# A change to a kernel

A Trainium2 kernel in Tile. Each change is traced through the code before it is run; then its result is given, and at the end why.

## The inputs

From the reference program:

~~~python
D_MODEL = 2048
BATCH = 1
SEQ = 512
DEPTH = 1
GRID_W = 64
MIX_DIM = D_MODEL
CONV_DIM = MIX_DIM // 2
NA_HEADS = 16
NA_HEAD_DIM = 64
NA_DIM = NA_HEADS * NA_HEAD_DIM
CONV_K = 31
WIN_H = 8
WIN_W = 16
IN_COLS = 2 * CONV_DIM + 3 * NA_DIM
D_FF = 5632
FFN_K = 3
EPS = 1e-6
kernel_name = "hybrid_conformer_conv_natten_convffn"
_drawn_inputs = setup_inputs
def setup_inputs(seed: int = 0) -> dict:
    key = jax.random.key(seed)
    ks = jax.random.split(key, 18)
    L = DEPTH
    def nrm(k, shape, scale):
        return jax.random.normal(k, shape, jnp.float32) * scale
    return {
        "x": nrm(ks[0], (BATCH, SEQ, D_MODEL), 1.0),
        "attn_norm_g": 1.0 + nrm(ks[1], (L, D_MODEL), 0.02),
        "w_in": nrm(ks[2], (L, D_MODEL, IN_COLS), D_MODEL ** -0.5),
        "conv_dw_w": nrm(ks[3], (L, CONV_K, CONV_DIM), CONV_K ** -0.5),
        "conv_dw_b": nrm(ks[4], (L, CONV_DIM), 0.02),
        "conv_ln_g": 1.0 + nrm(ks[5], (L, CONV_DIM), 0.02),
        "conv_ln_b": nrm(ks[6], (L, CONV_DIM), 0.02),
        "rpb": nrm(ks[7], (L, NA_HEADS, 2 * WIN_H - 1, 2 * WIN_W - 1), 0.1),
        "conv_out_g": 1.0 + nrm(ks[8], (L, CONV_DIM), 0.02),
        "na_out_g": 1.0 + nrm(ks[9], (L, NA_DIM), 0.02),
        "w_out": nrm(ks[10], (L, MIX_DIM, D_MODEL), MIX_DIM ** -0.5),
        "ffn_norm_g": 1.0 + nrm(ks[11], (L, D_MODEL), 0.02),
        "w_up": nrm(ks[12], (L, D_MODEL, 2 * D_FF), D_MODEL ** -0.5),
        "ffn_dw_w": nrm(ks[13], (L, FFN_K, 2 * D_FF), FFN_K ** -0.5),
        "ffn_dw_b": nrm(ks[14], (L, 2 * D_FF), 0.02),
        "w_down": nrm(ks[15], (L, D_FF, D_MODEL), D_FF ** -0.5),
        "final_norm_g": 1.0 + nrm(ks[16], (D_MODEL,), 0.02),
    }
def setup_inputs(seed=0):
    import zlib
    import numpy as np
    out = dict(_drawn_inputs(seed))
    spreads = {}
    factors = {'conv_dw_b': 2.711,
     'conv_ln_g': 4.234,
     'conv_ln_b': 4.912,
     'conv_out_g': 5.575,
     'na_out_g': 5.259,
     'ffn_norm_g': 5.03,
     'ffn_dw_b': 5.051,
     'final_norm_g': 2.902}
    for name, (base, spread) in spreads.items():
        noise = np.random.default_rng([zlib.crc32(name.encode()), seed]).standard_normal(out[name].shape)
        drawn = base * np.exp(spread * noise) if base else spread * noise
        out[name] = __import__('jax').numpy.asarray(drawn.astype(out[name].dtype))
    for name, factor in factors.items():
        out[name] = (out[name] * factor).astype(out[name].dtype)
    return out
~~~

## The kernel

This version passes the check below.

~~~python
from contextlib import ExitStack, contextmanager
import numpy as np
import concourse.bass as bass
import concourse.tile as tile
from concourse import mybir
from concourse.masks import make_identity
from concourse._compat import with_exitstack
F32 = mybir.dt.float32
F32R = mybir.dt.float32r
AF = mybir.ActivationFunctionType
ALU = mybir.AluOpType
AX = mybir.AxisListType
P = 128
D = 2048
S = 512
GW = 64
CONV = 1024
HEADS = 16
DH = 64
NA = 1024
CK = 31
WH = 8
WW = 16
FF = 5632
EPS = 1e-6
KD = D // P
NC_ = CONV // P
NP_ = HEADS // 2
NF = FF // P
U = 8
PAD = CK // 2
KW = 32
BLK = 16
NB = GW // BLK
KC0 = [0, 8, 24, 32]
H = S // 2
CH = 4
NCH = NF // CH
NT = 79
NR = 9
NEG = -1.0e30
ORDER = "aaaqqaqaaaqqaqqq"
NORM_AT = 5
PCOLS = [("g1", KD), ("dww", NC_ * CK), ("dwb", NC_), ("lng", NC_), ("lnb", NC_), ("cog", NC_),
         ("nag", NC_), ("g2", KD), ("fww", 2 * NF * 3), ("fwb", 2 * NF), ("g3", KD)]
POFF = {}
_o = 0
for _n, _w in PCOLS:
    POFF[_n] = _o
    _o += _w
NPAR = _o
@with_exitstack
def layer(ctx: ExitStack, tc: tile.TileContext, xT, w_in, w_out, w_up, w_down, par, tab, out):
    nc = tc.nc
    consts = ctx.enter_context(tc.tile_pool(name="consts", bufs=1))
    wpool = ctx.enter_context(tc.tile_pool(name="w", bufs=3))
    tp = ctx.enter_context(tc.tile_pool(name="t", bufs=NT))
    sm = ctx.enter_context(tc.tile_pool(name="sm", bufs=2))
    dram = ctx.enter_context(tc.tile_pool(name="dram", bufs=1, space=bass.MemoryType.DRAM))
    psm = ctx.enter_context(tc.tile_pool(name="psm", bufs=3, space=bass.MemoryType.PSUM))
    psa = ctx.enter_context(tc.tile_pool(name="psa", bufs=1, space=bass.MemoryType.PSUM))
    @contextmanager
    def shifted(by):
        at = tc.cur_priority
        tc.cur_priority = max(at + by, 0)
        yield
        tc.cur_priority = at + (tc.cur_priority - max(at + by, 0))
    def t2(name, dt=F32):
        return tp.tile([P, S], dt, tag="t2k", name=name)
    def t4(shape, name):
        return wpool.tile(shape, F32, tag="raw", name=name, bufs=NR)
    prm = consts.tile([P, NPAR], F32, name="prm")
    nc.sync.dma_start(prm, par)
    def pc(name, i):
        o = POFF[name] + i
        return prm[:, o:o + 1]
    ones = consts.tile([P, P], F32, name="ones")
    nc.vector.memset(ones, 1.0)
    ident = consts.tile([P, P], F32, name="ident")
    make_identity(nc, ident)
    def raw_unit(src, n):
        raw = t4([P, U * P], "raw")
        return raw, nc.sync.dma_start(raw[:, :n], src)
    def parts(raw, n):
        hi = wpool.tile([P, U * P], F32R, tag="whi", name="whi")
        lo = wpool.tile([P, U * P], F32R, tag="wlo", name="wlo")
        i = nc.scalar.activation(hi[:, :n], raw[:, :n], AF.Copy)
        j = nc.vector.tensor_sub(lo[:, :n], raw[:, :n], hi[:, :n].bitcast(F32))
        return hi, lo, i, j
    def unit(src, n):
        return parts(raw_unit(src, n)[0], n)[:2]
    def mm3(ps, w, wk, mh, ml, start, stop):
        hi, lo = w[:2]
        a = slice(wk * P, (wk + 1) * P)
        nc.tensor.matmul(ps, hi[:, a], mh, start=start, stop=False)
        nc.tensor.matmul(ps, hi[:, a], ml, start=False, stop=False)
        return nc.tensor.matmul(ps, lo[:, a], mh, start=False, stop=stop)
    steps = []
    def tick(behind):
        while steps:
            try:
                with tc.issue_after(behind.ins):
                    next(steps[0])
                return
            except StopIteration:
                steps.pop(0)
    def split(src, g, name):
        h, l = t2(name + "h", F32R), t2(name + "l", F32R)
        nc.scalar.activation(h, src, AF.Copy, scale=g)
        nc.vector.scalar_tensor_tensor(l, src, g, h.bitcast(F32), op0=ALU.mult, op1=ALU.subtract)
        return h, l
    def sum_sq(acc, src, first, to=slice(0, S)):
        if first:
            nc.scalar.activation(acc, src, AF.Square)
        else:
            q = t2("sq")[:, to]
            nc.scalar.activation(q, src, AF.Square)
            nc.vector.tensor_add(acc, acc, q)
    def rsqrt_steps(acc, n, name, to=slice(0, S), keep=True):
        m = (to.stop - to.start) // P
        ps = psa.tile([P, 2, S], F32, tag="sc", name="st")[:, 0]
        for i in range(m):
            nc.tensor.matmul(ps[:, i:i + 1], acc[:, to.start + i * P:to.start + (i + 1) * P], ones[:, 0:1],
                             start=True, stop=True)
        v, r, y = (sm.tile([P, S // P], F32, tag="rs" + c, name="rs" + c)[:, :m] for c in "vry")
        nc.vector.tensor_scalar(v, ps[:, :m], 1.0 / n, EPS, op0=ALU.mult, op1=ALU.add)
        nc.scalar.activation(r, v, AF.Sqrt)
        nc.vector.reciprocal(r, r)
        nc.vector.tensor_mul(y, v, r)
        nc.vector.tensor_mul(y, y, r)
        nc.vector.tensor_scalar(y, y, -0.5, 1.5, op0=ALU.mult, op1=ALU.add)
        nc.vector.tensor_mul(y, y, r)
        dg = t2("dg")
        for i in range(m):
            nc.vector.tensor_scalar(dg[:, i * P:(i + 1) * P], ident, y[:, i:i + 1], None, op0=ALU.mult)
        yield
        ps = psa.tile([P, 2, S], F32, tag="sc", name="st")[:, 0]
        nc.tensor.matmul(ps[:, :m * P], ones, dg[:, :m * P], start=True, stop=True)
        if not keep:
            return ps[:, :m * P]
        res = t2(name)
        nc.scalar.activation(res[:, to], ps[:, :m * P], AF.Copy)
        return res
    def rsqrt_of(*a, **k):
        g = rsqrt_steps(*a, **k)
        while True:
            try:
                next(g)
            except StopIteration as e:
                return e.value
    xs, x1, early = [], [], []
    acc1 = t2("acc1")
    pin = tc.keep_in_program_order
    first = [w_in[n, :, u * U * P:(u + 1) * U * P] for u in range(KD // U) for n in (NC_, 0)]
    for k in range(KD):
        x1.append(t2("x"))
        last = pin(nc.sync.dma_start(x1[k], xT[k]))
        h, l = t2("xh", F32R), t2("xl", F32R)
        pin(nc.scalar.activation(h, x1[k], AF.Copy, scale=pc("g1", k)))
        pin(nc.vector.scalar_tensor_tensor(l, x1[k], pc("g1", k), h.bitcast(F32), op0=ALU.mult, op1=ALU.subtract))
        xs.append((h, l))
        if k in (0, 2, 6, 15):
            raw, i = raw_unit(first[len(early)], U * P)
            pin(i)
            w = parts(raw, U * P)
            pin(w[2])
            pin(w[3])
            early.append(w[:2])
    early = [early[0], early[2], early[1], early[3]]
    rstd, late = [], []
    def stats1():
        for k in range(KD):
            sum_sq(acc1, x1[k], k == 0)
        for _ in range(3):
            yield
        rstd.append((yield from rsqrt_steps(acc1, D, "rstd1")))
    steps.append(stats1())
    def project(n):
        ps = psm.tile([P, S], F32, tag="mm", name="pj")
        for u in range(KD // U):
            w = early.pop(0) if early else unit(w_in[n, :, u * U * P:(u + 1) * U * P], U * P)
            for k in range(U):
                kk = u * U + k
                m = mm3(ps, w, k, xs[kk][0], xs[kk][1], kk == 0, kk == KD - 1)
            tick(m)
            while late:
                late.pop()()
        return ps
    ys, ypair = [], []
    def glu(i):
        pg, pv = project(NC_ + i), project(i)
        late.append(lambda: gated(i, pg, pv))
    def gated(i, pg, pv):
        g = t2("gate")
        nc.vector.tensor_mul(g, pg, rstd[0])
        nc.scalar.activation(g, g, AF.Sigmoid)
        nc.vector.tensor_mul(g, g, rstd[0])
        h = t2("ch")
        nc.vector.tensor_mul(h, pv, g)
        with shifted(600):
            if i % 2 == 0:
                ypair.append(t4([P, 2, S], "y"))
            y = ypair[-1][:, i % 2]
            o = POFF["dww"] + i * CK
            nc.vector.tensor_scalar(y, h, prm[:, o + PAD:o + PAD + 1], pc("dwb", i), op0=ALU.mult, op1=ALU.add)
            for j in range(CK):
                if j != PAD:
                    a, b = max(PAD - j, 0), S + min(PAD - j, 0)
                    nc.vector.scalar_tensor_tensor(y[:, a:b], h[:, a + j - PAD:b + j - PAD], prm[:, o + j:o + j + 1],
                                                   y[:, a:b], op0=ALU.mult, op1=ALU.add)
            ys.append(y)
    def group_a():
        acc = t2("acc")
        nc.vector.tensor_add(acc, ys[0], ys[1])
        for i in range(2, NC_):
            nc.vector.tensor_add(acc, acc, ys[i])
        ps = psa.tile([P, 2, S], F32, tag="sc", name="st")[:, 0]
        nc.tensor.matmul(ps, ones, acc, start=True, stop=True)
        mu = t2("mu")
        nc.vector.tensor_scalar(mu, ps, 1.0 / CONV, None, op0=ALU.mult)
        acc = t2("acc")
        for i in range(NC_):
            nc.vector.tensor_sub(ys[i], ys[i], mu)
            sum_sq(acc, ys[i], i == 0)
        r = rsqrt_of(acc, CONV, "rln")
        acc = t2("acc")
        for i in range(NC_):
            nc.vector.tensor_mul(ys[i], ys[i], r)
            nc.scalar.activation(ys[i], ys[i], AF.Silu, scale=pc("lng", i), bias=pc("lnb", i))
            sum_sq(acc, ys[i], i == 0)
        r = rsqrt_of(acc, CONV, "ra")
        for i in range(NC_):
            nc.vector.tensor_mul(ys[i], ys[i], r)
    aos = []
    acc_na = t2("accna")
    def grid(t, c0, w):
        return t.rearrange("p (r c) -> p r c", c=GW)[:, :, c0:c0 + w]
    def qkv(p):
        got = []
        for j, nm in enumerate("qkv"):
            ps = project(2 * NC_ + j * NP_ + p)
            if nm == "q":
                t = t2(nm)
                by = "p (r b c) -> p r b c"
                nc.vector.tensor_mul(t.rearrange("p (b r c) -> p r b c", b=NB, r=WH),
                                     ps.rearrange(by, b=NB, r=WH), rstd[0].rearrange(by, b=NB, r=WH))
            elif nm == "k":
                t = t2(nm)
                nc.vector.tensor_mul(t, ps, rstd[0])
            else:
                t = [t2("vw").rearrange("p (b k) -> p b k", b=2) for _ in range(NB // 2)]
                for b in range(NB):
                    nc.vector.tensor_mul(t[b // 2][:, b % 2].rearrange("p (r c) -> p r c", c=KW), grid(ps, KC0[b], KW),
                                         grid(rstd[0], KC0[b], KW))
            got.append(t)
        return got
    def attend(p, q, k, v):
        hps = [slice(j * DH, (j + 1) * DH) for j in range(2)]
        vt = []
        for half in range(2):
            ps = psa.tile([P, 4, P], F32, tag="tr", name="trv", bufs=2)
            for c in range(4):
                nc.tensor.transpose(ps[:, c, :], v[half][:, c // 2, c % 2 * P:(c % 2 + 1) * P], ident)
            t = t2("vt").rearrange("p (c k) -> p c k", c=4)
            nc.scalar.activation(t, ps, AF.Copy)
            vt.append(t)
        po = psa.tile([P, S], F32, tag="po", name="po")
        soft = []
        def scores(b0):
            both = psa.tile([P, 2, 2, 2 * P], F32, tag="sc", name="sc")
            for i in range(2):
                b = b0 + i
                for j, hp in enumerate(hps):
                    m = nc.tensor.matmul(both[:, j, i, :], q[hp, b * P:(b + 1) * P], grid(k, KC0[b], KW)[hp],
                                         start=True, stop=True)
                    if i or j:
                        pin(m)
            for j in range(2):
                tb = t2("tab").rearrange("p (i k) -> p i k", i=2)
                i = nc.sync.dma_start(tb, tab[2 * p + j][:, b0 // 2:b0 // 2 + 2])
                if p == 0:
                    pin(i)
                s = t2("s").rearrange("p (i k) -> p i k", i=2)
                nc.vector.scalar_tensor_tensor(s, both[:, j], DH ** -0.5, tb, op0=ALU.mult, op1=ALU.add)
                nm = sm.tile([P, 2], F32, tag="nm", name="nm")
                nc.vector.tensor_reduce(nm, s, axis=AX.X, op=ALU.max, negate=True)
                su = sm.tile([P, 2], F32, tag="su", name="su")
                for i in range(2):
                    nc.scalar.activation(s[:, i], s[:, i], AF.Exp, bias=nm[:, i:i + 1], accum_out=su[:, i:i + 1])
                nc.vector.reciprocal(su, su)
                for i in range(2):
                    nc.scalar.activation(s[:, i], s[:, i], AF.Copy, scale=su[:, i:i + 1])
                soft.append(s)
        pts = []
        def turn():
            pts.clear()
            for j in range(2):
                s = soft.pop(0)
                ps = psa.tile([P, 4, P], F32, tag="tr", name="trp", bufs=2)
                for i in range(2):
                    for ch in range(2):
                        m = nc.tensor.transpose(ps[:, 2 * i + ch, :], s[:, i, ch * P:(ch + 1) * P], ident)
                        if i or j or ch:
                            pin(m)
                pt = t2("pt").rearrange("p (c k) -> p c k", c=4)
                nc.scalar.activation(pt, ps, AF.Copy)
                pts.append(pt)
        def values(b0):
            for i in range(2):
                b = b0 + i
                for ch in range(2):
                    for j in (1, 0):
                        hp = hps[j]
                        m = nc.tensor.matmul(grid(po, b * BLK, BLK)[hp], vt[b // 2][:, 2 * (b % 2) + ch, hp],
                                             pts[j][:, 2 * i + ch, :], start=(ch == 0), stop=(ch == 1))
                        if (i, ch, j) != (0, 0, 1):
                            pin(m)
        yield
        scores(0)
        yield
        yield
        scores(2)
        turn()
        yield
        values(0)
        yield
        turn()
        yield
        values(2)
        ao = t2("ao")
        nc.scalar.activation(ao, po, AF.Copy)
        aos.append(ao)
        sum_sq(acc_na, ao, p == 0)
        yield
    p, n = -1, 0
    for step in ORDER:
        if step == "a":
            if n < 2:
                with tc.issue_after(last.ins):
                    glu(n)
            else:
                glu(n)
            n += 1
            continue
        p += 1
        steps.append(attend(p, *qkv(p)))
        if p == NORM_AT:
            with shifted(50):
                group_a()
    x2 = []
    for d in range(KD):
        xk = t2("x2")
        nc.sync.dma_start(xk, xT[d])
        x2.append(xk)
    def out_half(half, m, after=None):
        for d in range(KD):
            w = unit(w_out[half, d], U * P)
            ps = psm.tile([P, S], F32, tag="mm", name="po2")
            for k in range(U):
                i = mm3(ps, w, k, m[k][0], m[k][1], k == 0, k == U - 1)
            nc.vector.tensor_add(x2[d], x2[d], ps)
            tick(i)
            if after:
                after(d)
    ma = [split(ys[i], pc("cog", i), "ma") for i in range(NC_)]
    mb = []
    def norm_b():
        r = yield from rsqrt_steps(acc_na, NA, "rna")
        for i in range(NP_):
            nc.vector.tensor_mul(aos[i], aos[i], r)
            mb.append(split(aos[i], pc("nag", i), "mb"))
    steps.append(norm_b())
    out_half(0, ma)
    assert not steps
    acc2 = t2("acc2")
    xd = [dram.tile([P, S], F32, name=f"x2d{d}") for d in range(KD)]
    comb = [[] for _ in range(7)]
    def halves(src, c):
        t = t2("xc", F32R)
        nc.scalar.activation(t[:, :H], src, AF.Copy)
        nc.vector.tensor_sub(t[:, H:], src, t[:, :H].bitcast(F32))
        comb[c].append((t[:, :H], t[:, H:]))
    def after(d):
        nc.sync.dma_start(xd[d], x2[d])
        sum_sq(acc2, x2[d], d == 0)
        if d % 2 == 0:
            return
        b = []
        for i in (d - 1, d):
            t = t2("b")
            nc.scalar.activation(t, x2[i], AF.Copy, scale=pc("g2", i))
            b += [t[:, :H], t[:, H:]]
        b11, b12, b21, b22 = b
        t = t2("t")
        t1, t2_ = t[:, :H], t[:, H:]
        nc.vector.tensor_sub(t1, b11, b12)
        nc.vector.scalar_tensor_tensor(t2_, b22, -1.0, t1, op0=ALU.mult, op1=ALU.subtract)
        t = t2("t")
        t3, t4_ = t[:, :H], t[:, H:]
        nc.vector.tensor_sub(t3, b22, b12)
        nc.vector.scalar_tensor_tensor(t4_, t2_, -1.0, b21, op0=ALU.mult, op1=ALU.subtract)
        for c, f in enumerate((b11, t1, t2_, b21, t3, b22, t4_)):
            halves(f, c)
    out_half(1, mb, after)
    rstd2 = []
    def stats2():
        rstd2.append((yield from rsqrt_steps(acc2, D, "rstd2")))
    steps.append(stats2())
    def up(f):
        a11, a21, a22, a12 = (raw_unit(w_up[f, q], U * P)[0] for q in range(4))
        def product(c, w):
            w = parts(w, U * P)
            ps = (psa.tile([P, S], F32, tag="po", name="pu") if c == 6 else
                  psm.tile([P, S], F32, tag="mm", name="pu"))[:, :H]
            for k in range(U):
                m = mm3(ps, w, k, *comb[c][k], k == 0, k == U - 1)
            tick(m)
            return ps
        add = nc.vector.tensor_add
        uu, vv = t2("u"), t2("v")
        u, t, u2 = uu[:, :H], uu[:, H:], vv[:, :H]
        g, v = t2("g"), t2("vl")
        nc.scalar.activation(u, product(0, a11), AF.Copy)
        s_ = t4([P, U * P], "ws")
        add(s_, a21, a22)
        nc.scalar.activation(t, product(1, s_), AF.Copy)
        add(s_, s_, a11)
        add(u2, u, product(2, s_))
        add(t, t, u2)
        add(g[:, :H], u, product(3, a12))
        add(a21, a21, a11)
        ps = product(4, a21)
        add(u2, u2, ps)
        add(v[:, H:], t, ps)
        add(s_, s_, a12)
        add(g[:, H:], t, product(5, s_))
        add(v[:, :H], u2, product(6, a22))
        return g, v
    def conv3(a, n):
        y = t2("uy")
        o = POFF["fww"] + 3 * n
        nc.scalar.activation(y, a, AF.Identity, scale=prm[:, o + 1:o + 2], bias=pc("fwb", n))
        nc.vector.scalar_tensor_tensor(y[:, 1:], a[:, :S - 1], prm[:, o:o + 1], y[:, 1:], op0=ALU.mult, op1=ALU.add)
        nc.vector.scalar_tensor_tensor(y[:, :S - 1], a[:, 1:], prm[:, o + 2:o + 3], y[:, :S - 1],
                                       op0=ALU.mult, op1=ALU.add)
        return y
    def hidden(f):
        g, v = up(f)
        nc.vector.tensor_mul(g, g, rstd2[0])
        nc.vector.scalar_tensor_tensor(v, v, -1.0, rstd2[0], op0=ALU.mult, op1=ALU.mult)
        g, v = conv3(g, f), conv3(v, NF + f)
        nc.scalar.activation(g, g, AF.Silu)
        nc.vector.tensor_mul(g, g, v)
        return g
    def in_two(g):
        h, l = t2("hh", F32R), t2("hl", F32R)
        nc.scalar.activation(h, g, AF.Copy)
        nc.vector.tensor_sub(l, g, h.bitcast(F32))
        return h, l
    def down(f0, hs, ds):
        n = len(hs)
        for d0 in range(ds.start, ds.stop, U // n):
            w = unit(w_down[:, (f0 * KD + d0 * n) * P:(f0 * KD + d0 * n + U) * P], U * P)
            for d in range(d0, d0 + U // n):
                ps = psa.tile([P, S], F32, tag="tr", name="pd", bufs=2)
                for k in range(n):
                    mm3(ps, w, (d - d0) * n + k, *hs[k], k == 0, k == n - 1)
                t = t2("pdc")
                nc.scalar.activation(t, ps, AF.Copy)
                nc.gpsimd.dma_start(xd[d], t, accum_op=ALU.add)
    pend = None
    for c in range(NCH):
        hs = []
        for i in range(CH):
            hs.append(hidden(c * CH + i))
            at = [0, 4, 8, 12, 16] if c < NCH - 1 else [0, 0, 4, 8, 16]
            if pend is not None:
                down(*pend, slice(at[i], at[i + 1]))
        pend = (c * CH, [in_two(h) for h in hs])
    f0, hs = pend
    n = CH
    x2 = []
    for d in range(KD):
        xk = t2("x2")
        nc.sync.dma_start(xk, xd[d])
        x2.append(xk)
    ws = []
    for d0 in range(0, KD, 2):
        raw, _ = raw_unit(w_down[:, (f0 * KD + d0 * n) * P:(f0 * KD + (d0 + 2) * n) * P], 2 * n * P)
        for i in range(2):
            h, l = t2("dh", F32R), t2("dl", F32R)
            o = slice(i * n * P, (i + 1) * n * P)
            nc.scalar.activation(h, raw[:, o], AF.Copy)
            nc.vector.tensor_sub(l, raw[:, o], h.bitcast(F32))
            ws.append((h, l))
    def finish(d, r, to):
        nc.vector.scalar_tensor_tensor(x2[d][:, to], x2[d][:, to], pc("g3", d), r, op0=ALU.mult, op1=ALU.mult)
        nc.sync.dma_start(out[d, :, to], x2[d][:, to])
    done = None
    for t0 in range(0, S, S // 2):
        to = slice(t0, t0 + S // 2)
        acc3 = t2("acc3")
        for d in range(KD):
            ps = psm.tile([P, S], F32, tag="mm", name="pd")[:, to]
            for k in range(n):
                mm3(ps, ws[d], k, hs[k][0][:, to], hs[k][1][:, to], k == 0, k == n - 1)
            nc.vector.tensor_add(x2[d][:, to], x2[d][:, to], ps)
            sum_sq(acc3[:, to], x2[d][:, to], d == 0, to=to)
            if done is not None:
                finish(d, *done)
        done = (rsqrt_of(acc3, D, "rstd3", to=to, keep=False), to)
    for d in range(KD):
        finish(d, *done)
def _cols(a):
    return np.asarray(a).reshape(-1, P).T
def _units(w):
    k, n = w.shape
    return w.reshape(k // P, P, n // P, P).transpose(2, 1, 0, 3).reshape(n // P, P, k)
def kernel(**inputs):
    import concourse.bacc as bacc
    from concourse.bass_utils import run_bass_kernel_spmd
    a = {n: np.asarray(v) for n, v in inputs.items()}
    xT = np.ascontiguousarray(a["x"][0].T).reshape(KD, P, S)
    w_in = np.ascontiguousarray(_units(a["w_in"][0]))
    wo = a["w_out"][0]
    w_out = np.stack([_units(wo[:CONV]), _units(wo[CONV:])])
    w_up = _units(a["w_up"][0])
    wd = a["w_down"][0]
    w_down = np.concatenate([_units(wd[f * P:(f + CH) * P]).transpose(1, 0, 2).reshape(P, -1)
                             for f in range(0, NF, CH)], axis=1)
    wu = w_up.reshape(2, NF, P, KD // 2, 2, P).transpose(1, 0, 4, 2, 3, 5).reshape(NF, 4, P, U * P)
    w_up = np.ascontiguousarray(wu[:, [0, 2, 3, 1]])
    par = np.concatenate([
        _cols(a["attn_norm_g"][0]),
        a["conv_dw_w"][0].T.reshape(NC_, P, CK).transpose(1, 0, 2).reshape(P, -1),
        _cols(a["conv_dw_b"][0]), _cols(a["conv_ln_g"][0]), _cols(a["conv_ln_b"][0]),
        _cols(a["conv_out_g"][0]), _cols(a["na_out_g"][0]), _cols(a["ffn_norm_g"][0]),
        a["ffn_dw_w"][0].T.reshape(2 * NF, P, 3).transpose(1, 0, 2).reshape(P, -1),
        _cols(a["ffn_dw_b"][0]), _cols(a["final_norm_g"])], axis=1)
    rpb = a["rpb"][0]
    qr, qc = np.divmod(np.arange(P), BLK)
    kr, kc = np.divmod(np.arange(2 * P), KW)
    tab = np.full((HEADS, 3, P, 2 * P), NEG, rpb.dtype)
    for kind, b in ((0, 0), (1, 1), (2, 3)):
        c = b * BLK + qc[:, None]
        k = KC0[b] + kc[None, :]
        start = np.clip(c - WW // 2, 0, GW - WW)
        q_, k_ = np.nonzero((k >= start) & (k < start + WW))
        tab[:, kind, q_, k_] = rpb[:, kr[k_] - qr[q_] + WH - 1, (k - c)[q_, k_] + WW - 1]
    tab = np.ascontiguousarray(tab.transpose(0, 2, 1, 3))
    arrays = {"xT": xT, "w_in": w_in, "w_out": w_out, "w_up": w_up, "w_down": w_down,
              "par": np.ascontiguousarray(par), "tab": tab}
    nc = bacc.Bacc("TRN2", target_bir_lowering=False, num_devices=1, dynamic_dma_scratch_size=1024)
    args = [nc.dram_tensor(f"in_{n}", v.shape, mybir.dt.from_np(v.dtype), kind="ExternalInput").ap()
            for n, v in arrays.items()]
    out = nc.dram_tensor("out_T", (KD, P, S), F32, kind="ExternalOutput").ap()
    with tile.TileContext(nc) as tc:
        layer(tc, *args, out)
    r = run_bass_kernel_spmd(nc, [{f"in_{n}": v for n, v in arrays.items()}], core_ids=[0])
    return np.asarray(r.results[0]["out_T"]).reshape(D, S).T[None]
~~~

## The check

Each version is built for the chip and then run in the instruction-level simulator with its race detector on. The run must end, and the outputs must be finite and agree with the reference within bounds. A version can fail by a data race, a semaphore race, a deadlock, NaN or inf, wrong values, a read of memory that it has not written, or a refusal by the build. The simulator fills memory that was never written with NaN and refuses most reads of bytes that still belong to an earlier tile. Tile gives a tile its slot at its first write; tiles of one tag take their slots in the order in which the code first writes them, while other ready work may be reordered; a deadlock over slots is found when the kernel is built. The race detector takes semaphore waits and drains, with what follows from them, as order. Queue order serves between TensorE's matmuls and transposes, except in the row-tile case below; on another engine it does not order a compute instruction's write after an earlier compute instruction's read, whatever the distance. It also counts as data races, when nothing orders them, two engines on one PSUM bank and 32-partition quadrant, reads included; two matmuls from different row tiles of one tiling mode into one bank and quadrant; and two Pool instructions in which different Q7 cores both read or both write the same 16 partitions, the cores being counted from each operand's start partition. A wait on an engine's compute instruction covers its earlier compute instructions. Most reads of SBUF or PSUM bytes last written under another tensor's name are refused, padding included.

## Change 1, to the kernel above

~~~diff
--- before.py
+++ after.py
@@ -38,9 +38,11 @@
 NCH = NF // CH
 NT = 79
 NR = 9
+AHEAD = 2
 NEG = -1.0e30
 ORDER = "aaaqqaqaaaqqaqqq"
 NORM_AT = 5
+RA_AFTER = 5
 PCOLS = [("g1", KD), ("dww", NC_ * CK), ("dwb", NC_), ("lng", NC_), ("lnb", NC_), ("cog", NC_),
          ("nag", NC_), ("g2", KD), ("fww", 2 * NF * 3), ("fwb", 2 * NF), ("g3", KD)]
 POFF = {}
@@ -95,15 +97,24 @@
         nc.tensor.matmul(ps, hi[:, a], mh, start=start, stop=False)
         nc.tensor.matmul(ps, hi[:, a], ml, start=False, stop=False)
         return nc.tensor.matmul(ps, lo[:, a], mh, start=False, stop=stop)
-    steps = []
+    steps, asteps = [], []
     def tick(behind):
-        while steps:
-            try:
-                with tc.issue_after(behind.ins):
-                    next(steps[0])
-                return
-            except StopIteration:
-                steps.pop(0)
+        for todo in (steps, asteps):
+            while todo:
+                try:
+                    with tc.issue_after(behind.ins):
+                        next(todo[0])
+                    break
+                except StopIteration:
+                    todo.pop(0)
+    plan, made = [], []
+    def weights():
+        at = weights.at
+        weights.at += 1
+        while len(made) < min(at + 1 + AHEAD, len(plan)):
+            made.append(plan[len(made)]())
+        return made[at]
+    weights.at = 0
     def split(src, g, name):
         h, l = t2(name + "h", F32R), t2(name + "l", F32R)
         nc.scalar.activation(h, src, AF.Copy, scale=g)
@@ -166,7 +177,18 @@
             pin(w[2])
             pin(w[3])
             early.append(w[:2])
-    early = [early[0], early[2], early[1], early[3]]
+    for i in (0, 2, 1, 3):
+        plan.append(lambda i=i: early[i])
+    a_, q_ = iter(range(NC_)), iter(range(NP_))
+    for step in ORDER:
+        i = next(a_ if step == "a" else q_)
+        for n in ((NC_ + i, i) if step == "a" else (2 * NC_ + j * NP_ + i for j in range(3))):
+            for u in range(KD // U):
+                plan.append(lambda n=n, u=u: unit(w_in[n, :, u * U * P:(u + 1) * U * P], U * P))
+    del plan[4:8]
+    for half in range(2):
+        for d in range(KD):
+            plan.append(lambda half=half, d=d: unit(w_out[half, d], U * P))
     rstd, late = [], []
     def stats1():
         for k in range(KD):
@@ -178,7 +200,7 @@
     def project(n):
         ps = psm.tile([P, S], F32, tag="mm", name="pj")
         for u in range(KD // U):
-            w = early.pop(0) if early else unit(w_in[n, :, u * U * P:(u + 1) * U * P], U * P)
+            w = weights()
             for k in range(U):
                 kk = u * U + k
                 m = mm3(ps, w, k, xs[kk][0], xs[kk][1], kk == 0, kk == KD - 1)
@@ -209,11 +231,15 @@
                     nc.vector.scalar_tensor_tensor(y[:, a:b], h[:, a + j - PAD:b + j - PAD], prm[:, o + j:o + j + 1],
                                                    y[:, a:b], op0=ALU.mult, op1=ALU.add)
             ys.append(y)
+    ma, ra = [], []
     def group_a():
+        yield
+        yield
         acc = t2("acc")
         nc.vector.tensor_add(acc, ys[0], ys[1])
         for i in range(2, NC_):
             nc.vector.tensor_add(acc, acc, ys[i])
+        yield
         ps = psa.tile([P, 2, S], F32, tag="sc", name="st")[:, 0]
         nc.tensor.matmul(ps, ones, acc, start=True, stop=True)
         mu = t2("mu")
@@ -222,15 +248,19 @@
         for i in range(NC_):
             nc.vector.tensor_sub(ys[i], ys[i], mu)
             sum_sq(acc, ys[i], i == 0)
-        r = rsqrt_of(acc, CONV, "rln")
+        yield
+        yield
+        r = yield from rsqrt_steps(acc, CONV, "rln")
         acc = t2("acc")
         for i in range(NC_):
             nc.vector.tensor_mul(ys[i], ys[i], r)
             nc.scalar.activation(ys[i], ys[i], AF.Silu, scale=pc("lng", i), bias=pc("lnb", i))
+            ma.append(split(ys[i], pc("cog", i), "ma"))
+        for i in range(NC_):
             sum_sq(acc, ys[i], i == 0)
-        r = rsqrt_of(acc, CONV, "ra")
-        for i in range(NC_):
-            nc.vector.tensor_mul(ys[i], ys[i], r)
+        for _ in range(RA_AFTER):
+            yield
+        ra.append((yield from rsqrt_steps(acc, CONV, "ra")))
     aos = []
     acc_na = t2("accna")
     def grid(t, c0, w):
@@ -345,33 +375,37 @@
         p += 1
         steps.append(attend(p, *qkv(p)))
         if p == NORM_AT:
-            with shifted(50):
-                group_a()
+            asteps.append(group_a())
     x2 = []
     for d in range(KD):
         xk = t2("x2")
         nc.sync.dma_start(xk, xT[d])
         x2.append(xk)
-    def out_half(half, m, after=None):
+    def out_half(m, read):
         for d in range(KD):
-            w = unit(w_out[half, d], U * P)
+            w = weights()
             ps = psm.tile([P, S], F32, tag="mm", name="po2")
             for k in range(U):
                 i = mm3(ps, w, k, m[k][0], m[k][1], k == 0, k == U - 1)
-            nc.vector.tensor_add(x2[d], x2[d], ps)
             tick(i)
-            if after:
-                after(d)
-    ma = [split(ys[i], pc("cog", i), "ma") for i in range(NC_)]
-    mb = []
+            read(d, ps)
+    mb, wait = [], []
     def norm_b():
         r = yield from rsqrt_steps(acc_na, NA, "rna")
         for i in range(NP_):
             nc.vector.tensor_mul(aos[i], aos[i], r)
             mb.append(split(aos[i], pc("nag", i), "mb"))
+    def read_a(d, ps):
+        wait.append((d, ps))
+        while ra and wait:
+            d, ps = wait.pop(0)
+            t = t2("oa")
+            nc.vector.tensor_mul(t, ps, ra[0])
+            nc.vector.tensor_add(x2[d], x2[d], t)
     steps.append(norm_b())
-    out_half(0, ma)
-    assert not steps
+    assert len(ma) == NC_
+    out_half(ma, read_a)
+    assert not steps and not asteps and not wait
     acc2 = t2("acc2")
     xd = [dram.tile([P, S], F32, name=f"x2d{d}") for d in range(KD)]
     comb = [[] for _ in range(7)]
@@ -380,7 +414,8 @@
         nc.scalar.activation(t[:, :H], src, AF.Copy)
         nc.vector.tensor_sub(t[:, H:], src, t[:, :H].bitcast(F32))
         comb[c].append((t[:, :H], t[:, H:]))
-    def after(d):
+    def after(d, ps):
+        nc.vector.tensor_add(x2[d], x2[d], ps)
         nc.sync.dma_start(xd[d], x2[d])
         sum_sq(acc2, x2[d], d == 0)
         if d % 2 == 0:
@@ -401,40 +436,60 @@
         nc.vector.scalar_tensor_tensor(t4_, t2_, -1.0, b21, op0=ALU.mult, op1=ALU.subtract)
         for c, f in enumerate((b11, t1, t2_, b21, t3, b22, t4_)):
             halves(f, c)
-    out_half(1, mb, after)
     rstd2 = []
     def stats2():
         rstd2.append((yield from rsqrt_steps(acc2, D, "rstd2")))
+    def factors(f):
+        def make(c):
+            if c == 0:
+                a[:] = [raw_unit(w_up[f, q], U * P)[0] for q in range(4)] + [t4([P, U * P], "ws")]
+            a11, a21, a22, a12, s_ = a
+            if c == 1:
+                add(s_, a21, a22)
+            elif c == 2:
+                add(s_, s_, a11)
+            elif c == 4:
+                add(a21, a21, a11)
+            elif c == 5:
+                add(s_, s_, a12)
+            return parts((a11, s_, s_, a12, a21, s_, a22)[c], U * P)[:2]
+        a = []
+        return [lambda c=c: make(c) for c in range(7)]
+    add = nc.vector.tensor_add
+    def down_units(c, i):
+        at = [0, 4, 8, 12, 16] if c < NCH - 1 else [0, 0, 4, 8, 16]
+        return range(at[i], at[i + 1], U // CH) if c else ()
+    def down_weights(f0, d0):
+        return w_down[:, (f0 * KD + d0 * CH) * P:(f0 * KD + d0 * CH + U) * P]
+    for c in range(NCH):
+        for i in range(CH):
+            plan.extend(factors(c * CH + i))
+            for d0 in down_units(c, i):
+                plan.append(lambda c=c, d0=d0: unit(down_weights((c - 1) * CH, d0), U * P))
+    out_half(mb, after)
     steps.append(stats2())
     def up(f):
-        a11, a21, a22, a12 = (raw_unit(w_up[f, q], U * P)[0] for q in range(4))
-        def product(c, w):
-            w = parts(w, U * P)
+        def product(c):
+            w = weights()
             ps = (psa.tile([P, S], F32, tag="po", name="pu") if c == 6 else
                   psm.tile([P, S], F32, tag="mm", name="pu"))[:, :H]
             for k in range(U):
                 m = mm3(ps, w, k, *comb[c][k], k == 0, k == U - 1)
             tick(m)
             return ps
-        add = nc.vector.tensor_add
         uu, vv = t2("u"), t2("v")
         u, t, u2 = uu[:, :H], uu[:, H:], vv[:, :H]
         g, v = t2("g"), t2("vl")
-        nc.scalar.activation(u, product(0, a11), AF.Copy)
-        s_ = t4([P, U * P], "ws")
-        add(s_, a21, a22)
-        nc.scalar.activation(t, product(1, s_), AF.Copy)
-        add(s_, s_, a11)
-        add(u2, u, product(2, s_))
+        nc.scalar.activation(u, product(0), AF.Copy)
+        nc.scalar.activation(t, product(1), AF.Copy)
+        add(u2, u, product(2))
         add(t, t, u2)
-        add(g[:, :H], u, product(3, a12))
-        add(a21, a21, a11)
-        ps = product(4, a21)
+        add(g[:, :H], u, product(3))
+        ps = product(4)
         add(u2, u2, ps)
         add(v[:, H:], t, ps)
-        add(s_, s_, a12)
-        add(g[:, H:], t, product(5, s_))
-        add(v[:, :H], u2, product(6, a22))
+        add(g[:, H:], t, product(5))
+        add(v[:, :H], u2, product(6))
         return g, v
     def conv3(a, n):
         y = t2("uy")
@@ -457,14 +512,13 @@
         nc.scalar.activation(h, g, AF.Copy)
         nc.vector.tensor_sub(l, g, h.bitcast(F32))
         return h, l
-    def down(f0, hs, ds):
-        n = len(hs)
-        for d0 in range(ds.start, ds.stop, U // n):
-            w = unit(w_down[:, (f0 * KD + d0 * n) * P:(f0 * KD + d0 * n + U) * P], U * P)
-            for d in range(d0, d0 + U // n):
+    def down(hs, ds):
+        for d0 in ds:
+            w = weights()
+            for d in range(d0, d0 + U // CH):
                 ps = psa.tile([P, S], F32, tag="tr", name="pd", bufs=2)
-                for k in range(n):
-                    mm3(ps, w, (d - d0) * n + k, *hs[k], k == 0, k == n - 1)
+                for k in range(CH):
+                    mm3(ps, w, (d - d0) * CH + k, *hs[k], k == 0, k == CH - 1)
                 t = t2("pdc")
                 nc.scalar.activation(t, ps, AF.Copy)
                 nc.gpsimd.dma_start(xd[d], t, accum_op=ALU.add)
@@ -473,11 +527,11 @@
         hs = []
         for i in range(CH):
             hs.append(hidden(c * CH + i))
-            at = [0, 4, 8, 12, 16] if c < NCH - 1 else [0, 0, 4, 8, 16]
-            if pend is not None:
-                down(*pend, slice(at[i], at[i + 1]))
-        pend = (c * CH, [in_two(h) for h in hs])
-    f0, hs = pend
+            if c == NCH - 1 and i == CH - 1:
+                hs = [in_two(h) for h in hs]
+            down(pend, down_units(c, i))
+        pend = hs if c == NCH - 1 else [in_two(h) for h in hs]
+    hs = pend
     n = CH
     x2 = []
     for d in range(KD):
@@ -486,7 +540,7 @@
         x2.append(xk)
     ws = []
     for d0 in range(0, KD, 2):
-        raw, _ = raw_unit(w_down[:, (f0 * KD + d0 * n) * P:(f0 * KD + (d0 + 2) * n) * P], 2 * n * P)
+        raw, _ = raw_unit(down_weights(NF - CH, d0), U * P)
         for i in range(2):
             h, l = t2("dh", F32R), t2("dl", F32R)
             o = slice(i * n * P, (i + 1) * n * P)
~~~

### Trace

1. Hunks, in order.
 - Constants `AHEAD = 2` and `RA_AFTER = 5`.
 - `tick` serves two lists, `steps` and `asteps`. `weights()` makes entries of `plan` ahead of use (tags `raw`, `whi`, `wlo`).
 - `plan` is filled with the early units, the w_in units and the w_out units; `project` takes `weights()`.
 - `group_a` becomes a generator that makes `ma` (tag `t2k`) from unnormalised `ys` and appends `ra`. It uses PSUM tag `sc`.
 - `out_half(m, read)`; `read_a` multiplies by `ra[0]` into a new `oa` tile (`t2k`).
 - `factors`, `down_units` and `down_weights` move the w_up sums and the w_down units into `plan`; `up` and `down` use `weights()`.
 - In the last chunk `in_two` moves ahead of the last `down`.

2. Does the plan order equal the order of use? `first` holds (NC_,u0), (0,u0), (NC_,u1), (0,u1). `for i in (0, 2, 1, 3)` gives NC_ u0, NC_ u1, 0 u0, 0 u1, which is what `glu(0)` consumes. `del plan[4:8]` drops the four lambdas of the first "a". Later "a" steps give NC_+i then i, and "q" steps give 2*NC_+j*NP_+i for j = 0..2, the same as `glu` and `qkv`. Lambdas bind by default arguments. For FFN, each `c, i` extends seven factors and then the down units, and `hidden` followed by `down` takes them so. For c = 0 `down_units` is `()`, so `down(None, ())` does nothing. For the last c, i = 0 gives `range(0, 0, 2)`, and i = 3 gives d0 = 8..14. The order agrees.

3. Can `whi`/`wlo` (3 slots) deadlock? At use `at`, entries up to `at+2` exist, so at, at+1 and at+2 are open: exactly three. Entry at+2 needs the slot of at-1, whose matmuls stand earlier in the code. First trips: at=0 returns early units; at=1 makes entry 3, already written; at=2 makes entry 4, the fifth tile, when two have been consumed. Middle trips stay at three; at the end `min(..., len(plan))` stops growth. Every slot wait points backward in the code, so no cycle forms.

4. Tag `raw`, 9 slots. Four are held by the `y` pairs until group_a's last `sum_sq`; a prefetched raw dies within `parts`, leaving five for streaming. In FFN, `factors(f)` opens four raws and `ws`, which gets its slot at `add(s_, a21, a22)`. The c=0 entry of f+1 runs only after c=6 of f was made, so the code-live peak is five.

5. Are the in-place sums right under prefetch? c=1: s=a21+a22; c=2: s+=a11; c=4: a21+=a11; c=5: s+=a12; c=6 uses a22. Each `parts` reads its source before the next entry changes it, in the old sequence. Tile tracks the write-after-read pairs across ACT and DVE. `add` is bound before `out_half(mb, after)` first pulls a factor.

6. Is `ra` ready before the three `mm` banks fill? group_a is appended after p = 5. q6 and q7 give 3*2*2 = 12 ticks. Its calls: 1 and 2 idle; 3 sums; 4 `mu` and squares; 5 idle; 6 first part of rln; 7 finishes rln, makes `ma`, squares; 8-11 idle; 12 first part of ra; 13 appends `ra`. Call 7 falls in q7's first tick, so `assert len(ma) == NC_` holds. Call 13 is the tick of out_half d=0, which precedes `read(d, ps)`; `wait` empties at once. At most one bank waits, and `asteps` is popped there.

7. Are `ys` complete at call 3? The eighth "a" is at ORDER index 12; its `gated` runs after q5's first tick, before group_a is appended. Eight entries exist.

8. `steps` count. An attend takes 7 ticks. Backlog after q5 is 7, after q6 8, after q7 9. norm_b then runs at out ticks 10 and 11 of 16. The assert holds, and `mb` is filled before `out_half(mb, after)`.

9. Tag `sc` has one buffer, shared by attend and group_a, which now alternate. Does a tile stay open across a yield? In `rsqrt_steps` the first `ps` is read by `tensor_scalar` before the yield, and the second is copied to `res`; `scores` reads `both` in the same call. None is carried over, and the slot release separates engines on those banks. PSUM stays 3+2+2+1 = 8 banks.

10. Tag `t2k`, 79 slots; the new peak has `ma` alongside `xs`. At q7's first tick: xs 32, ma 16, aos 6, attend6 q/k/vw 4, acc_na, rstd, rln, acc: 62, plus `sq`. At q7's fourth tick: 32+16+6+3, attend6's q, k, vt and s 6, q7's q 1: 64. When `scores(2)` and `pt` come, half of xs is dead. In out_half(ma): x2 16, ma 16, mb 16, aos 8, ra and oa: about 60. Fits. In the last chunk, early `in_two` adds 8 to pend's 8, yet `comb`'s 56 are dead after that `hidden`.

11. Are values kept? `ra` is one value per token, identical on all partitions, so it commutes with the contraction over channels: W(ys*g)*ra equals W(ys*ra*g). The LayerNorm's own `r` is still applied before Silu. `x2` gets `oa` before `after` adds the second half.

12. Operands of the new `tensor_mul(t, ps, ra[0])`: one PSUM and one SBUF input with SBUF output; the Trainium skill allows VectorE a single PSUM tensor input. `ra[0]`, `ma` and `oa` are each written under their own names before being read.

13. Removed waits: `ma` no longer follows a multiply by `ra`, and nothing else read that product. `shifted(50)` was priority only. Added SBUF tags: none, so space is unchanged.

14. Weighing: no fault was found. The riskiest new access is `read_a` holding an `mm` bank until `ra` exists; the tick before `read(d, ps)` at d=0 closes it by the count of 13 calls. Remaining risk lies in slot scheduling under priority shifts, whose builder code is not printed. A pass is expected.

Verdict before the run: it passes the check (chance of passing: 86 in 100).

### Result

The version passed the check. It also gave the right result on a Trainium2 chip.

## Why change 1 passed

A near version deadlocked:

~~~text
DeadlockException: Deadlock detected!
Tile po2_4214 (needed by I-4215, InstMatmult from kernel.py::97) is waiting for a slot of tag 'mm' of pool 'psm' (bufs=3); all of that tag's slots are held by po2_4079, po2_4124, po2_4168.
Tile whi_4340 (needed by I-4342, InstActivation from kernel.py::89) is waiting for a slot of tag 'whi' (without tag= or offset=, a tile's tag is its name) of pool 'w' (bufs=3); all of that tag's slots are held by whi_4164, whi_4210, whi_4290.
[cut]
~~~

From that version to this one:

~~~diff
--- before.py
+++ after.py
@@ -39,8 +39,8 @@
 NT = 79
 NR = 9
-AHEAD = 1
+AHEAD = 2
 NEG = -1.0e30
 ORDER = "aaaqqaqaaaqqaqqq"
-NORM_AT = 6
+NORM_AT = 5
 RA_AFTER = 5
 PCOLS = [("g1", KD), ("dww", NC_ * CK), ("dwb", NC_), ("lng", NC_), ("lnb", NC_), ("cog", NC_),
@@ -234,4 +234,6 @@
     ma, ra = [], []
     def group_a():
+        yield
+        yield
         acc = t2("acc")
         nc.vector.tensor_add(acc, ys[0], ys[1])
~~~

The easiest place to break is `read_a`, which keeps each `mm` bank in `wait` until `ra` exists, while `psm` has three. The rule comes from the code and the message: a fourth `po2` cannot be written while three wait on a step that code issues only after it.

`NORM_AT = 5` keeps it right. `group_a` appends `ra` on its 13th call; q6 and q7 give 12 ticks, so call 13 is out_half's tick at d=0, before `read(d, ps)`. At most one bank waits.

The near version has `NORM_AT = 6` and lacks the two leading yields. It needs 11 calls but q7 gives only six, so call 11 is the tick at d=4. The reads of d=0, 1 and 2 are still queued, and the matmul for d=3 needs a fourth bank before its tick. The message shows this: po2_4214 waits and po2_4079, po2_4124 and po2_4168 hold `mm`. The wait on `whi` is likely a consequence, as weights are freed only by matmuls. `AHEAD` does not enter this count. The two added yields delay `ra` by two calls; the earlier `NORM_AT` gains six ticks. `NORM_AT = 5` without those yields was not run.

The trace in hindsight. Step 6 decided it: its 13 calls, 12 ticks and one waiting bank recount exactly, and step 14 names the same access and the same closing line. The backlogs 7, 8 and 9 in step 8, the 62 and 64 slots in step 10 and the eight banks in step 9 also recount. One sentence of step 3 is false: not every slot wait points backward. The four early units are written before any matmul in the code, so with three `whi` slots the fourth waits on matmuls of `glu(0)` that stand later. The kernel before the change has the same wait and passes, so the verdict is not touched. Step 14's open doubt, slot scheduling under priority shifts, rested on builder code that is not printed; the build and the chip run settle it for this version.

To carry over. When PSUM reads are deferred until a stepped generator yields a factor, and `tc.issue_after` queues the steps' matmuls behind those of the consuming loop, count its calls against the ticks before and during that loop; the tiles left waiting must stay below the tag's slots before the next tile's first write.
